# A change to a kernel

A Trainium2 kernel in raw Bass. Each change is traced through the code before it is run; then its result is given, and at the end why.

## The inputs

From the reference program:

~~~python
D_MODEL = 1024
BATCH = 1
SEQ = 512
DEPTH = 1
ROPE_THETA = 10000.0
NORM_EPS = 1e-6
Q_BLOCK = 128
DIFF_HEADS = 4
DIFF_HEAD_DIM = 64
DIFF_V_DIM = 2 * DIFF_HEAD_DIM
DIFF_WIDTH = DIFF_HEADS * DIFF_V_DIM
DIFF_QK_COLS = DIFF_HEADS * 2 * DIFF_HEAD_DIM
MLA_HEADS = 4
MLA_NOPE = 128
MLA_ROPE = 64
MLA_V = 128
MLA_Q_RANK = 384
MLA_KV_RANK = 256
MLA_WIDTH = MLA_HEADS * MLA_V
SPLIT_SIZES = (DIFF_QK_COLS, DIFF_QK_COLS, DIFF_WIDTH, DIFF_WIDTH,
               MLA_Q_RANK, MLA_KV_RANK, MLA_ROPE, MLA_WIDTH,
               D_MODEL, D_MODEL)
IN_COLS = sum(SPLIT_SIZES)
GRID_W = 64
CTX_LEN = 256
N_MIXERS = 2
N_HY_LAYERS = (DEPTH + N_MIXERS - 1) // N_MIXERS
N_ML_LAYERS = DEPTH // N_MIXERS
EPS = 1e-6
SHORT_W = 3
HY_EMB_BANDS = 16
HY_EMB_DIM = 1 + 2 * HY_EMB_BANDS
HY_FILTER_WIDTH = 64
HY_MAX_DECAY = math.log(1e-2) / 0.3
HY_MIN_DECAY = math.log(1e-2) / 1.5
ML_INNER = 2 * D_MODEL
ML_HEADS = 4
ML_HEAD_DIM = ML_INNER // ML_HEADS
ML_QKV_BLOCK = 4
def setup_inputs(seed=0):
    out = dict(first_inputs(seed))
    for name, value in second_inputs(seed + 1).items():
        if name != "x":
            out[name + "_2"] = value
    return out
def setup_inputs(seed=0):
    import zlib
    import numpy as np
    out = dict(_drawn_inputs(seed))
    spreads = {}
    factors = {'diff_lambda_q1': 8.0,
     'diff_lambda_k1': 5.835,
     'diff_lambda_q2': 200.0,
     'diff_lambda_k2': 2.683,
     'diff_subln': 4.235,
     'mla_q_norm': 8.0,
     'mla_kv_norm': 8.0,
     'mod_b_2': 3.383,
     'norm_g_2': 8.0,
     'final_g_2': 19.799,
     'hy_b_in_2': 8.0,
     'hy_sc_b_2': 8.0,
     'hy_f_b1_2': 8.0,
     'hy_f_b2_2': 7.698,
     'hy_f_b3_2': 7.082,
     'hy_freq_2': 8.0,
     'hy_b_out_2': 200.0,
     'ffn_conv_b_2': 59.027}
    for name, (base, spread) in spreads.items():
        noise = np.random.default_rng([zlib.crc32(name.encode()), seed]).standard_normal(out[name].shape)
        drawn = base * np.exp(spread * noise) if base else spread * noise
        out[name] = jnp.asarray(drawn.astype(out[name].dtype))
    for name, factor in factors.items():
        out[name] = (out[name] * factor).astype(out[name].dtype)
    return out
~~~

## The kernel

This version passes the check below. Parts that the changes do not touch are left out, as marked.

~~~python
from contextlib import ExitStack
import math
import numpy as np
import concourse.bass as bass
from concourse import mybir
F32 = mybir.dt.float32
BF16 = mybir.dt.bfloat16
F32R = mybir.dt.float32r
I32 = mybir.dt.int32
ALU = mybir.AluOpType
ACT = mybir.ActivationFunctionType
AX = mybir.AxisListType
P = 128
SEQ, D = 512, 1024
TT = SEQ // P
KD = D // P
NORM_EPS = 1e-6
HEADS = 4
HALF = 32
UNITS = 2 * HEADS
Q_RANK, KV_RANK = 384, 256
KQ, KKV = Q_RANK // P, KV_RANK // P
DIFF_SCALE = 64 ** -0.5
# ... lines 24 to 27 left out
ROWS, COLS = SEQ // 64, 64
# ... lines 29 to 31 left out
FW = 64
# ... lines 33 to 58 left out
for _name, _n in (("ident", P), ("norm_in", KD), ("norm_g1", KD), ("norm_g2", KD), ("q_norm", KQ), ("kv_norm", KKV),
                  ("hy_b_in", 24), ("hy_sc_w", 72), ("hy_sc_b", 24), ("conv_w", 9 * KF), ("conv_b", KF),
                  ("cond", KD), ("mod_b", 4 * KD), ("minus_t", TT), ("f_b", 3), ("freq", 1)):
    SMALL[_name] = slice(_at, _at + _n)
# ... lines 63 to 66 left out
for _name, _n in (("pos_emb", SEQ), ("f_w1", FW), ("f_w2", FW), ("f_w3", 2 * FW)):
    EARLY[_name] = slice(_at, _at + _n)
# ... lines 69 to 72 left out
for _name, _n in (("inv_freq", HALF), ("lam", 4 * 64), ("subln", P)):
    ROWED[_name] = slice(_at, _at + _n)
# ... lines 75 to 81 left out
C_DOWN = C_UP + KF // 2
DOWN_K = (8, 8, 6)
N_CHUNKS = C_DOWN + 2 * len(DOWN_K)
# ... lines 85 to 91 stand in the diff
def build_program(nc, x_d, pos_d, stream_d, mod_d, mod_b_d, small_d, early_d, rowed_d, masks_d,
                  tables_d, deltas_d, rows_d, spill_d, mod_spill_d, out_d):
    ctx = ExitStack()
    sems = {}
    def sem(name):
        if name not in sems:
            sems[name] = ctx.enter_context(nc.semaphore(name))
        return sems[name]
    with ctx:
# ... lines 101 to 119 left out
        hT = sb_twice("hT", [P, KD, SEQ])
        ring = sb_twice("ring", [P, RING, SLOT])
        mod_g = sb("mod_g", [P, 2, D])
        row = sb_twice("row", [P, D])
        small = sb("small", [P, N_SMALL])
        pos_sb = sb("pos_sb", [P, TT], I32)
        masks = sb("masks", [P, 2, P], BF16)
        stat = sb("stat", [P, 96])
        sums = sb("sums", [P, 64])
# ... lines 129 to 132 left out
        bank = [ctx.enter_context(nc.psum_tensor(f"bank{i}", [P, 512], F32))[:, :] for i in range(8)]
        def at(kb, n, tiles=None):
            ap = arena[:, int(kb * 256):int(kb * 256) + n]
            return ap if tiles is None else ap.rearrange("p (a b) -> p a b", a=tiles)
        ident = small[:, SMALL["ident"]]
        def sm(name, i, parts=P):
# ... lines 139 to 145 stand in the diff
        kn = at(32, 2048, HEADS)
        mv = at(40, 2048, TT)
        qrT = at(48, 1024, 2)
        krT = at(52, 512)
# ... lines 150 to 152 left out
        cqT = at(91, KQ * SEQ, KQ)
        ckv_low = at(65, KKV * SEQ, KKV)
        ckvT = at(71, KKV * SEQ, KKV)
        roped = [at(75, 2048, TT), at(83, 2048, TT)]
        kr2 = at(83, TT * P, TT)
        qr = at(85, 1024, TT)
# ... lines 159 to 169 left out
        o_sq = at(73, 512, TT)
        o_tok = [at(107, 512, TT), at(109, 512, TT)]
        sgd = at(91, KD * SEQ, KD)
        sgm = at(32, KD * SEQ, KD)
# ... lines 174 to 190 left out
        rope_tmp = row[:, SEQ:D]
# ... lines 192 to 216 left out
        x_low = x_sb[:].rearrange("p a (b c) -> p (a b) c", c=SEQ)
# ... lines 218 to 223 left out
        SS, RS, SS_L, RS_L, SS_H, RS_H, SS2, RS2 = 0, 4, 8, 16, 24, 32, 40, 44
        MHALF, ONE, NLAM, CSILU, RNORM = 64, 68, 69, 70, 78
        def st(c, n=1, parts=P):
            return stat[0:parts, c:c + n]
        def chunk(c):
            return ring[:, slot_of(c), :]
        def chunk_landed(eng, c, more=0):
# ... lines 231 to 240 left out
        FIRST_MGATE = len(pieces)
        pieces += [(C_MGATE, j, "fill_done", 4) for j in range(4)]
        FIRST_GATE = len(pieces)
# ... lines 244 to 290 left out
        def score_place(a, i):
            return ((2 + a, 384), (4, 256 * a), (2 + a, 0), (a, 0))[i]
# ... lines 293 to 297 left out
        NORM_BANK = (2, 3)
        N2_BANKS = (1, 2)
# ... lines 300 to 307 stand in the diff
            return {"n1": 1, "lat": 5, "x3_left": 21, "x3": 25, "x4_left": 29, "x4": 33}[name] + i
        def mod_sum(j):
            return mod_back[:, j * P:(j + 1) * P]
        cq_low = chunk(C_UQ)[:, KQ * UQ_W:KQ * UQ_W + KQ * SEQ].rearrange("p (k t) -> p k t", k=KQ)
# ... lines 312 to 319 left out
        def _(sp):
# ... lines 321 to 333 left out
            sp.dma_start(masks[:], masks_d.rearrange("p (a b) -> p a b", a=2)).then_inc(sem("constants_in"), 16)
# ... lines 335 to 344 left out
            with nc.sync.Fori(0, 7, 2) as past:
                for t in range(2):
                    c = C_UP + 2 + t
                    sp.wait_ge(sem("up_done"), 4 * past + 4 * (t + 1))
                    sp.dma_start(chunk(c), stream_d[past + c]).then_inc(sem(f"chunk_landed{slot_of(c)}"), 16)
# ... lines 350 to 356 left out
        def _(pe):
# ... lines 358 to 366 left out
            def product3(out, lefts, rights, start=True, stop=True, terms=((0, 0), (0, 1), (1, 0))):
                passes = [(part(l[i]), part(r[j])) for i, j in terms
                          for l, r in zip(lefts, rights)]
                for n, (l, r) in enumerate(passes):
                    ins = nc.tensor.matmul(out, l, r, start=start and n == 0, stop=stop and n == len(passes) - 1)
                return ins
# ... lines 373 to 376 left out
            def first_tiles(p, low_input, b0, name, tag, readers, turned, between=None, tile_end=None):
                turned(0)
                turned(1)
                for k in range(KD):
                    pe.wait_ge(sem(f"{tag}_high"), k + 1)
                    for i in range(PIECES):
                        low, high = piece_parts(p + i)
                        if k == 0:
                            pe.wait_ge(sem("piece_high"), p + i + 1)
# ... lines 386 to 391 left out
                for i in range(PIECES):
                    low, high = piece_parts(p + i)
                    pe.wait_ge(sem("piece_low"), p + i + 1)
# ... lines 395 to 402 left out
            def split_tile(p, low_input, b, name, out, count):
                pe.wait_ge(sem("piece_low"), p + 1)
                take(b, out, count)
                low, high = piece_parts(p)
                product3(bank[b], [(high[:, k, :], low[:, k, :]) for k in range(KD)],
                         [(hT[:, k, :], low_input[:, k, :]) for k in range(KD)]).then_inc(sem(name), 1)
# ... lines 409 to 421 left out
            def first_chunk():
                for k in range(KD):
                    pe.wait_ge(sem("n1_high"), k + 1)
                    if k % 2 == 0:
                        pe.wait_ge(sem("piece_high"), k // 2 + 1)
# ... lines 427 to 434 left out
                for q in range(PIECES):
                    pe.wait_ge(sem("piece_low"), q + 1)
                    pe.wait_ge(sem("input_split"), low_at("n1", 2 * q + 1))
                    low, high = piece_parts(q)
                    for m in range(TT):
                        tokens = slice(m * P, (m + 1) * P)
                        product3(bank[4 + m], [(hT[:, 2 * q + i, tokens], x_low[:, 2 * q + i, tokens]) for i in range(2)],
                                 [(high[:, i * 512:(i + 1) * 512], low[:, i * 512:(i + 1) * 512]) for i in range(2)],
                                 start=False, stop=q == PIECES - 1, terms=((0, 1), (1, 0))).then_inc(sem("in_done"), 1)
            def project_tokens(p, n_pieces, width, b0, name, held_by, inputs, high_part, low_part, by_tile=0,
                               between=None):
# ... lines 446 to 452 left out
                for q in range(n_pieces - by_tile):
                    pe.wait_ge(sem("piece_low"), p + q + 1)
# ... lines 455 to 461 left out
                if by_tile:
                    pe.wait_ge(sem("piece_low"), p + n_pieces)
# ... lines 464 to 501 left out
            pe.wait_ge(sem("piece_low"), FIRST_UQ + KQ)
            uq = [piece_parts(FIRST_UQ + k) for k in range(KQ)]
            for m in range(TT):
                tokens = slice(m * P, (m + 1) * P)
                take(4 + m, "qr_out", m + 1)
                product3(bank[4 + m][:, 0:256], [(cqT[:, k, tokens], cq_low[:, k, tokens]) for k in range(KQ)],
                         [two_parts(w, None, slice(512, 768)) for w in uq]).then_inc(sem("latq_done"), 1)
            for h in range(HEADS):
                take(4 + h, "qn_out", h + 1)
                product3(bank[4 + h], [two_parts(w, None, slice(h * P, (h + 1) * P)) for w in uq],
                         [(cqT[:, k, :], cq_low[:, k, :]) for k in range(KQ)]).then_inc(sem("latq_done"), 1)
            pe.wait_ge(sem("lat_low"), KQ + KKV)
            pe.wait_ge(sem("piece_low"), FIRST_UKV + 1)
            ukv = [piece_parts(FIRST_UKV + j) for j in range(2)]
            for h in range(HEADS):
                take(4 + h, "latk_out", h + 1)
                product3(bank[4 + h], [two_parts(ukv[0], k, slice(h * P, (h + 1) * P)) for k in range(KKV)],
                         [(ckvT[:, k, :], ckv_low[:, k, :]) for k in range(KKV)]).then_inc(sem("latk_done"), 1)
            pe.wait_ge(sem("qr_out"), TT)
            for b in range(2):
                take(b, "qrT_out", b + 1)
                turn(b, [qr[:, m, b * P:(b + 1) * P] for m in range(TT)]).then_inc(sem("qr_turned"), 1)
            pe.wait_ge(sem("piece_low"), FIRST_UKV + 2)
            for m in range(TT):
                tokens = slice(m * P, (m + 1) * P)
                take(4 + m, "latk_out", HEADS + m + 1)
                product3(bank[4 + m], [(ckvT[:, k, tokens], ckv_low[:, k, tokens]) for k in range(KKV)],
                         [two_parts(ukv[1], k, slice(0, 512)) for k in range(KKV)]).then_inc(sem("latk_done"), 1)
            pe.wait_ge(sem("constants_in"), 48)
            def scores(u):
# ... lines 532 to 538 stand in the diff
                    pe.wait_ge(sem("qrT_out"), 2)
# ... lines 540 to 567 stand in the diff
                    for k in range(KD):
# ... lines 569 to 582 stand in the diff
                    b = 5 + i % 2
                    pe.wait_ge(sem("probs_ready"), 4 * u + i + 1)
                    take(b, "pT_out", 4 * u + i + 1)
                    turn(b, [p1[:, OFF[i] + j * P:OFF[i] + (j + 1) * P] for j in range(i + 1)]).then_inc(sem("p_turned"), 1)
                def weigh(i):
                    pe.wait_ge(sem("pT_out"), 4 * u + i + 1)
                    v = mv if latent else dv
                    if i == 0:
                        take(7, "o_read", u + 1)
                    product(bank[7][:, i * P:(i + 1) * P],
                            [(pT[i % 2][:, j * P:(j + 1) * P], v[:, j, h * P:(h + 1) * P])
                             for j in range(i + 1)]).then_inc(sem("pv_done"), 1)
                turn_probs(0)
                turn_probs(1)
                weigh(0)
# ... lines 598 to 619 stand in the diff
                if i:
                    pe.wait_ge(sem("net_out"), i)
                else:
# ... lines 623 to 630 stand in the diff
                    net_layer(NET_AFTER.index(i), 4)
            for i in range(2 * KD):
                o = ((qT, kT), (qn, dv))[i // KD]
                d = i % KD
                if d == 0:
                    pe.wait_ge(sem("oT_low"), (HEADS, UNITS)[i // KD])
                if i % 2 == 0:
                    pe.wait_ge(sem("piece_low"), FIRST_PD + i // 2 + 1)
                low, high = piece_parts(FIRST_PD + i // 2)
                c = slice(i % 2 * P, (i % 2 + 1) * P)
                take(d, "merge_out", i + 1)
                product3(bank[d], [(high[:, k, c], low[:, k, c]) for k in range(HEADS)],
                         [(o[0][:, k, :], o[1][:, k, :]) for k in range(HEADS)]).then_inc(sem("merge_done"), 1)
            def modulation(j):
# ... lines 645 to 649 left out
                for c in range(j * KD, (j + 1) * KD):
                    ins = nc.tensor.matmul(bank[3][:, c:c + 1], mod_sum(c), st(ONE), start=True, stop=True)
                ins.then_inc(sem("modc_done"), 1)
                take(2, "modg_out", j + 1)
                nc.tensor.matmul(bank[2], ones_sq, mod_g[:, j // 2, (j % 2) * 512:(j % 2) * 512 + 512],
                                 start=True, stop=True).then_inc(sem("modg_done"), 1)
            def abs_norm(n):
# ... lines 657 to 659 left out
                nc.tensor.matmul(bank[b][0:1, :], st(ONE), abs_sum[n], start=True, stop=True).then_inc(sem("norm_done"), 1)
            def wo_tile(i):
                n, m = i // TT, i % TT
                p, tokens, out = FIRST_WO + PIECES * n, slice(m * P, (m + 1) * P), bank[i % 2]
                lefts, rights = [], []
# ... lines 665 to 670 left out
                if m == 0:
                    for k in range(KD):
                        if n == 0:
                            pe.wait_ge(sem("sgd_high"), k + 1)
                        if k % 2 == 0:
                            pe.wait_ge(sem("piece_high"), p + k // 2 + 1)
                        product3(out, lefts[k:k + 1], rights[k:k + 1], start=k == 0, stop=False, terms=((0, 0),))
                    for low_left in (n, 1 - n):
                        for k in range(KD):
                            if low_left and n == 0:
                                pe.wait_ge(sem("sgd_low"), k + 1)
                            if not low_left and k % 2 == 0:
                                pe.wait_ge(sem("piece_low"), p + k // 2 + 1)
# ... lines 684 to 686 left out
                elif m < TT - 1:
                    product3(out, lefts, rights).then_inc(sem("wo_done"), 1)
# ... lines 689 to 756 left out
            def turn_normed(tag, src, k, banks):
# ... lines 758 to 763 left out
                turn(b, [src[:, m, k * P:(k + 1) * P] for m in range(TT)]).then_inc(sem(f"{tag}_turned"), 1)
# ... lines 765 to 868 left out
            with nc.tensor.Fori(0, 2 * KF - first, 8) as done:
                for t in range(8):
                    i = first + t
                    pe.wait_ge(sem("piece_low"), done + (FIRST_UP + i + 1))
# ... lines 873 to 884 left out
        def _(act):
            def wait(name, count):
                act.wait_ge(sem(name), count)
            def copy(out, in_):
                return nc.scalar.activation(out, in_, ACT.Copy)
            def split_high(p, past=0):
# ... lines 891 to 894 left out
                if p >= PIECES:
                    name, count = piece_done(p - PIECES)
                    wait(name, 2 * past + count)
                low, high = piece_parts(p)
                copy(part(high), low).then_inc(sem("piece_high"), 1)
            squares = [0]
            def square(x, c, name, i, scratch=junk):
# ... lines 902 to 905 left out
                nc.scalar.activation(scratch[:, 0:x.shape[1]], x, ACT.Square, accum_out=st(c)).then_inc(sem("squares_done"), 1)
# ... lines 907 to 912 left out
            for k in range(KD):
                wait("n1_turned", k + 1)
                nc.scalar.activation(part(hT[:, k, :]), bank[k % 4], ACT.Identity, scale=sm("norm_in", k)).then_inc(sem("n1_high"), 1)
                if k in (1, 3):
                    split_high(2 + k // 2)
            nc.scalar.activation(st(CSILU, KD), small[:, SMALL["cond"]], ACT.Silu).then_inc(sem("cond_ready"), 1)
# ... lines 919 to 921 left out
            def net_out(i):
                wait("net_angle", i + 1)
                rows = slice(0, FW if i < 2 else P)
                nc.scalar.activation(net[0][rows, :], net[1][rows, :], ACT.Sin).then_inc(sem("net_out"), 1)
# ... lines 926 to 928 left out
            def input_out(i):
# ... lines 930 to 933 left out
                else:
                    c = LAT_W * (i // 4 - 3)
# ... lines 936 to 947 stand in the diff
            for p in range(4, 15):
                split_high(p)
# ... lines 950 to 974 left out
            for i in range(1 + KQ + KKV):
                wait("lat_turned", i + 1)
                b = bank[i % 4]
                if i == 0:
                    ins = copy(krT, b)
                elif i <= KQ:
                    ins = nc.scalar.activation(part(cqT[:, i - 1, :]), b, ACT.Identity, scale=sm("q_norm", i - 1))
                else:
                    ins = nc.scalar.activation(part(ckvT[:, i - 1 - KQ, :]), b, ACT.Identity, scale=sm("kv_norm", i - 1 - KQ))
                ins.then_inc(sem("lat_out"), 1)
            split_high(FIRST_UKV)
            for h in range(HEADS):
                wait("latq_done", TT + h + 1)
                nc.scalar.activation(qn[:, h, :], bank[4 + h], ACT.Identity, scale=-MLA_SCALE).then_inc(sem("qn_out"), 1)
            split_high(FIRST_UKV + 1)
            for h in range(HEADS):
                wait("latk_done", h + 1)
                copy(kn[:, h, :], bank[4 + h]).then_inc(sem("latk_out"), 1)
            for b in range(2):
                wait("qr_turned", b + 1)
                nc.scalar.activation(qrT[:, b, :], bank[b], ACT.Identity, scale=-MLA_SCALE).then_inc(sem("qrT_out"), 1)
            for m in range(TT):
                wait("latk_done", HEADS + m + 1)
                copy(mv[:, m, :], bank[4 + m]).then_inc(sem("latk_out"), 1)
                split_high(FIRST_MGATE + m)
            def exps(u):
# ... lines 1001 to 1007 stand in the diff
                        wait("probs_ready", 4 * u)
                    for i in range(TT):
                        b, c = score_place(a, i)
                        n = (i + 1) * P
                        p = (probs2 if a else probs1[u % 2])[:, OFF[i]:OFF[i] + n]
# ... lines 1013 to 1018 stand in the diff
            def probs_out(u):
                for i in range(TT):
# ... lines 1021 to 1025 left out
            def output_out(u):
                wait("o_turned", u + 1)
                high, whole = (qn, dv) if u >= HEADS else (qT, kT)
                copy(whole[:, u % HEADS, :], bank[6])
                copy(part(high[:, u % HEADS, :]), bank[6]).then_inc(sem("oT_out"), 1)
            exps(0)
            fill_out(0)
            for u in range(UNITS):
# ... lines 1034 to 1039 stand in the diff
                if u:
                    output_out(u - 1)
                if u >= 2:
                    split_high(FIRST_GATE + u - 2)
            act.dma_start(early, early_d).then_inc(sem("early_in"), 16)
            split_high(FIRST_GATE + 6)
            split_high(FIRST_GATE + 7)
            wait("mod_pool_done", MOD_POOL)
            for i in range(12):
                if i - 2 in NET_AFTER:
                    net_out(NET_AFTER.index(i - 2))
                split_high(FIRST_GATE + 8 + i)
                wait("gate_done", i + 1)
                dst = sgd[:, 4 + i, :] if i < 4 else sgm[:, i - 4, :]
                nc.scalar.activation(dst, bank[i % 4], ACT.Sigmoid).then_inc(sem("gate_out"), 1)
                if i == 2:
                    output_out(UNITS - 1)
                    nc.scalar.activation(sgd[:, 0:4, :], sgd[:, 0:4, :], ACT.Sigmoid).then_inc(sem("sgd_ready"), 1)
            act.dma_start(norm_row, rows_d[0:1, :].partition_broadcast(P).rearrange("p a d -> p (a d)")).then_inc(sem("norm_row_in"), 16)
            wait("o_ready", UNITS)
            wait("mod_spilled", 16 * MOD_POOL // 2)
            act.dma_start(bias_row, rows_d[3:4, :]).then_inc(sem("filter_rows_in"), 16)
            wait("gate_done", 12)
# ... lines 1063 to 1085 left out
            def decay_out(i):
# ... lines 1087 to 1089 left out
                nc.scalar.activation(decay[i % 2], deltas[:, n * 512:n * 512 + 512], ACT.Exp,
                                     scale=sm("minus_t", t)).then_inc(sem("decay_ready"), 1)
# ... lines 1092 to 1101 left out
            def modg_copy(j):
                wait("modg_done", j + 1)
                copy(mod_g[:, j // 2, (j % 2) * 512:(j % 2) * 512 + 512], bank[2]).then_inc(sem("modg_out"), 1)
# ... lines 1105 to 1151 left out
            def high_out(tag, s, banks):
                for k in range(KD):
                    wait(f"{tag}_turned", k + 1)
                    nc.scalar.activation(part(hT[:, k, :]), bank[banks[k % len(banks)]], ACT.Identity,
                                         scale=modc[:, (2 * s + 1) * KD + k:(2 * s + 1) * KD + k + 1],
# ... lines 1157 to 1163 left out
            def hy_out(dst, b, tile, name):
                nc.scalar.activation(dst, bank[b], ACT.Identity, scale=sm("hy_sc_w", 24 + tile),
                                     bias=hy_mid[:, tile:tile + 1]).then_inc(sem(name), 1)
                nc.scalar.activation(bank[b], bank[b], ACT.Identity, bias=sm("hy_b_in", tile)).then_inc(sem(name), 1)
# ... lines 1168 to 1243 left out
            def up_step(j, past=0):
                split_high(FIRST_UP + 2 * j + 4, past)
                if j >= 2:
                    wait("hid_out", past + (j - 1))
                    copy(part(hid_highs)[:, past + (j - 2), :], hid[:, past + (j - 2), :]).then_inc(sem("hid_high"), 1)
# ... lines 1249 to 1251 left out
            def silu(j, past=0):
                wait("conv_done", past + j)
# ... lines 1254 to 1267 left out
            def store_left(m):
                wait("x_rs", 2 * TT + m + 1)
                nc.scalar.activation(out_tok[m][:, 0:512], out_tok[m][:, 0:512], ACT.Copy, scale=st(RS_L + m)).then_inc(sem("y_left"), 1)
# ... lines 1271 to 1282 left out
        def _(pool):
            steps = [0]
            def wait(name, count):
                pool.wait_ge(sem(name), count)
            def link(ins):
                steps[0] += 1
                ins.then_inc(sem("pool_step"), 1)
                pool.wait_ge(sem("pool_step"), steps[0])
            def rsqrt(dst, src, n, width, name):
                link(nc.gpsimd.tensor_scalar(st(dst, n), st(src, n), 1.0 / width, NORM_EPS, ALU.mult, ALU.add))
                nc.gpsimd.tensor_tensor(st(dst, n), st(dst, n), st(MHALF, n), ALU.pow).then_inc(sem(name), 1)
# ... lines 1294 to 1296 left out
            def rsqrt_sum(dst, src, left, name):
                link(nc.gpsimd.tensor_scalar(st(dst), st(src), 1.0 / D, st(left), ALU.mult, ALU.add))
                nc.gpsimd.tensor_tensor(st(dst), st(dst), st(MHALF), ALU.pow).then_inc(sem(name), 1)
            link(nc.gpsimd.memset(st(MHALF, 4), -0.5))
            nc.gpsimd.memset(st(ONE), 1.0).then_inc(sem("one_ready"), 1)
# ... lines 1302 to 1307 left out
            def load_dve(j):
                if j == 0:
                    wait("pT_out", 4 * UNITS)
                    wait("pv_done", 4 * UNITS)
                elif j == 1:
                    wait("o_ready", UNITS)
# ... lines 1314 to 1321 left out
            def head_roots(h):
                wait("o_ss", h + 1)
                rsqrt(RS_H + 4 * (h % 2), SS_H + 4 * (h % 2), 4, P, "roots")
# ... lines 1325 to 1328 left out
            cb = st(CSILU, KD).unsqueeze(2).broadcast_to([P, KD, C])
            for j in range(MOD_POOL):
# ... lines 1331 to 1344 left out
                if j == ROOTS_AFTER[0]:
                    latent_roots()
# ... lines 1347 to 1353 stand in the diff
            load_dve(1)
            wait("o_turned", UNITS)
# ... lines 1356 to 1360 left out
            def split_low(p, past=0):
                wait("piece_high", past + (p + 1))
                subtract(*piece_parts(p)).then_inc(sem("piece_low"), 1)
# ... lines 1364 to 1424 left out
            def up_step(j, past=0):
                split_low(FIRST_UP + 2 * j + 4, 2 * past)
                if j >= 2:
                    wait("hid_high", past + (j - 1))
# ... lines 1429 to 1434 left out
            with nc.gpsimd.Fori(0, 13, 4) as past:
                for t in range(4):
                    up_step(2 + t, past)
# ... lines 1438 to 1448 left out
        def _(dve):
            steps = [0]
            V = nc.vector
            def wait(name, count):
                dve.wait_ge(sem(name), count)
            def link(ins):
                steps[0] += 1
                ins.then_inc(sem("dve_step"), 1)
                dve.wait_ge(sem("dve_step"), steps[0])
            def split_low(p):
                wait("piece_high", p + 1)
                low, high = piece_parts(p)
                V.tensor_tensor(part(low), low, part(high), ALU.subtract).then_inc(sem("piece_low"), 1)
            def wrap(r, a, k, quarter):
# ... lines 1463 to 1466 left out
                link(V.scalar_tensor_tensor(out=r, in0=k, scalar=-PI_2, in1=r, op0=ALU.mult, op1=ALU.add))
                link(V.scalar_tensor_tensor(out=r, in0=k, scalar=-PI_3, in1=r, op0=ALU.mult, op1=ALU.add))
# ... lines 1469 to 1476 stand in the diff
            split_low(0)
            for k in range(KD):
                wait("n1_high", k + 1)
                V.scalar_tensor_tensor(out=part(x_low[:, k, :]), in0=bank[k % 4], scalar=sm("norm_in", k), in1=part(hT[:, k, :]),
# ... lines 1481 to 1490 left out
            for i, t in enumerate((sin_t, cos_t)):
                wrap(t, ang, rope_tmp[:, 0:128], i).then_inc(sem("angle_ready"), 1)
# ... lines 1493 to 1496 left out
            prod = rope_tmp[:, 0:128].rearrange("p (a c) -> p a c", a=2)
            link(V.tensor_tensor(prod, lam[:, :, 0, :], lam[:, :, 1, :], ALU.mult))
            V.tensor_reduce(sums[:, 62:64], prod, AX.X, ALU.add).then_inc(sem("lambda_sums"), 1)
# ... lines 1500 to 1509 left out
            def mod_chunk(j):
                C = MOD_DVE_COLS
                wait(f"modw_in{j % 2}", 16 * (MOD_POOL // 2 + j // 2 + 1))
                acc = mod_g[:].rearrange("p a b -> p (a b)")[:, j * C:(j + 1) * C]
                w = modw_dve[j % 2]
                for k in range(KD):
                    ins = V.scalar_tensor_tensor(out=acc, in0=w[:, k, :], scalar=st(CSILU + k), in1=acc, op0=ALU.mult, op1=ALU.add)
                    if k < KD - 1:
                        link(ins)
                ins.then_inc(sem("mod_dve_done"), 1)
# ... lines 1520 to 1533 stand in the diff
                def angles(t):
                    return t.rearrange("p (m one c) -> p m one c", m=TT, one=1)
                src, out = by_pair(lat[:, :, 640:704]), by_pair(kr2[:, :, 0:64])
                t4 = rope_tmp[:, 0:TT * 64].rearrange("p (m two c) -> p m two c", m=TT, two=2)
                V.tensor_tensor(t4[:, :, 0:1], src[:, :, 1:2], angles(nsin_t), ALU.mult)
                link(V.tensor_tensor(t4[:, :, 1:2], src[:, :, 0:1], angles(sin_t), ALU.mult))
                link(V.tensor_tensor(out, src, angles(cos_t).broadcast_to([P, TT, 2, HALF]), ALU.mult))
# ... lines 1541 to 1545 left out
            for i in range(8):
                wait("in_done", in_done_at(i))
                wait("rope_out", i) if i else wait("lambda_sums", 1)
                rope_tile(roped[i // 4][:, i % 4, :], in_bank(i), i % 4, 8).then_inc(sem("rope_out"), 1)
# ... lines 1550 to 1554 left out
            link(V.tensor_scalar(st(NLAM), sums[:, 61:62], sums[:, 60:61], LAMBDA_INIT, ALU.subtract, ALU.subtract))
# ... lines 1556 to 1559 left out
            for s, (a, n) in enumerate(((0, Q_RANK), (Q_RANK, KV_RANK))):
                for m in range(TT):
                    ins = V.tensor_scalar(lat[:, m, a:a + n], lat[:, m, a:a + n], st(RS_L + 4 * s + m), None, ALU.mult)
# ... lines 1563 to 1569 left out
                V.scalar_tensor_tensor(out=part(low[:, k, :]), in0=bank[(i + 1) % 4], scalar=norm, in1=part(high[:, k, :]),
                                       op0=ALU.mult, op1=ALU.subtract).then_inc(sem("lat_low"), 1)
            for m in range(TT):
# ... lines 1573 to 1579 stand in the diff
            sub = rowed[:, ROWED["subln"]].unsqueeze(1).broadcast_to([P, HEADS, P])
            for m in range(TT):
                g = dgate[:, m, :].rearrange("p (h c) -> p h c", h=HEADS)
                V.scalar_tensor_tensor(out=g, in0=g, scalar=1.0 - LAMBDA_INIT, in1=sub, op0=ALU.mult,
                                       op1=ALU.mult).then_inc(sem("dgate_ready"), 1)
            for p in range(FIRST_MGATE, FIRST_GATE):
                split_low(p)
# ... lines 1587 to 1593 stand in the diff
                    return V.tensor_reduce(sums[:, o:o + 1], bank[b][:, c:c + (i + 1) * P], AX.X, ALU.min)
                for i in range(TT):
                    ins = maximum(0, i)
                if not latent:
                    ins = maximum(1, 1)
                ins.then_inc(sem("neg_max"), 1)
                if not latent:
                    for i in (0, 2, 3):
                        ins = maximum(1, i)
                    ins.then_inc(sem("neg_max"), 1)
            def combine(u):
# ... lines 1605 to 1613 left out
                link(V.tensor_scalar(weighted, sums[:, base + 8:base + 12], st(NLAM), None, ALU.mult))
# ... lines 1615 to 1617 left out
                for i in range(TT):
                    s = slice(OFF[i], OFF[i] + (i + 1) * P)
                    V.scalar_tensor_tensor(out=probs1[u % 2][:, s], in0=probs2[:, s], scalar=ratio[:, i:i + 1],
                                           in1=probs1[u % 2][:, s], op0=ALU.mult, op1=ALU.add).then_inc(sem("probs_ready"), 1)
            def output(u):
                base = 32 * (u % 2)
                o = o_tok[u % 2]
                wait("pv_done", 4 * u + 4)
                if u >= 2:
# ... lines 1627 to 1639 stand in the diff
                    link(V.tensor_tensor(o, o, r, ALU.mult))
                    g = dgate
# ... lines 1642 to 1645 left out
            def split_output(u):
                high, low = ((qn, dv) if u >= HEADS else (qT, kT))
# ... lines 1648 to 1652 left out
            for u in range(UNITS):
                if u + 1 < UNITS:
# ... lines 1655 to 1658 left out
                if u + 1 < UNITS:
                    combine(u + 1)
                if u >= 2:
                    split_output(u - 2)
                    split_low(FIRST_GATE + u - 2)
            gate_output(UNITS - 1)
            split_output(UNITS - 2)
            wait("mod_b_in", 16)
            wait("cond_ready", 1)
            for p in range(FIRST_GATE + 6, FIRST_PD + 4):
                split_low(p)
                if p == FIRST_GATE + 9:
                    split_output(UNITS - 1)
# ... lines 1672 to 1677 left out
            wait("gate_out", 12)
# ... lines 1679 to 1748 left out
            def scale_n2(m):
                wait("x2_rs", m + 1)
                wait("x2_ready", m + 1)
                V.tensor_scalar(x_norm[:, m, :], x_sb[:, m, :], st(RS2 + m), None, ALU.mult).then_inc(sem("n2_scaled"), 1)
# ... lines 1753 to 1802 left out
            def halves(ap):
# ... lines 1804 to 1823 left out
            def pointwise(c, beside):
# ... lines 1825 to 1840 left out
                groups = step(V.tensor_tensor(u[:, 1], u[:, 1], bf[:, 0], ALU.add))
# ... lines 1842 to 1923 left out
            V.reciprocal(st(RNORM, KD), bank[2][:, 0:KD]).then_inc(sem("rnorm_read"), 1)
# ... lines 1925 to 1951 left out
            for i in range(2 * TT + 1):
# ... lines 1953 to 1959 left out
                if i > TT:
# ... lines 1961 to 1963 left out
                    V.tensor_scalar(x_norm[:, m, :], x_sb[:, m, :], st(RS + m), None, ALU.mult).then_inc(sem("n3_scaled"), 1)
            input_full("n3", 1, N3_BANKS, hT_low)
            input_low("n3", hT_low)
            def conv_step(j, past=0):
                wait("up_done", 2 * past + (2 * j + 1))
                if j >= 2:
                    wait("hid_out", past + (j - 1))
                out = conv[j % 2].rearrange("p (r c) -> p r c", c=COLS)
                src = bank[2 * j % 8].rearrange("p (r c) -> p r c", c=COLS)
                for t, (dr, dc) in enumerate(TAPS):
# ... lines 1974 to 1977 left out
                    else:
                        dve.wait_ge(sem("tap_added"), 8 * past + (8 * j + t))
# ... lines 1980 to 1984 left out
            def gate_step(j, past=0):
                wait("silu_out", past + (j + 1))
                wait("up_done", 2 * past + (2 * j + 2))
                V.tensor_tensor(hid[:, past + j, :], conv[j % 2], bank[(2 * j + 1) % 8], ALU.mult).then_inc(sem("hid_out"), 1)
# ... lines 1989 to 1996 left out
            for i in range(2 * TT + 1):
# ... lines 1998 to 2007 left out
                if i > TT:
                    m = i - TT - 1
                    wait("x_rs", 2 * TT + m + 1)
                    V.tensor_scalar(out_tok[m][:, 512:D], out_tok[m][:, 512:D], st(RS_L + m), None, ALU.mult).then_inc(sem("y_ready"), 1)
# ... lines 2012 to 2026 left out
    both = np.stack([np.cos(angle), np.sin(angle)])
# ... lines 2028 to 2033 left out
def kernel(**inputs):
# ... lines 2035 to 2063 left out
    for half in (0, FW):
        stream[C_FOUT, half:half + FW, 0:2 * D] = a["hy_f_wout_2"][0]
    hy = a["hy_w_in_2"][0]
    for c in range(4):
        tiles = [8 + 2 * c, 16 + 2 * c, 9 + 2 * c, 17 + 2 * c]
# ... lines 2069 to 2104 left out
    for half in (0, FW):
# ... lines 2106 to 2113 left out
    masks = np.zeros((P, 2, P), f32)
    masks[:, 0, :] = np.eye(P)
    masks[:, 1, :] = np.where(np.arange(P)[None, :] > np.arange(P)[:, None], MASKED, 0.0)
    rows = np.stack([a["norm_final"], a["hy_b_out_2"][0], a["final_g_2"], a["hy_bias_2"][0]])
# ... lines 2118 to 2132 left out
~~~

## The check

Each version is built for the chip and then run in the instruction-level simulator with its race detector on. The run must end, and the outputs must be finite and agree with the reference within bounds. A version can fail by a data race, a semaphore race, a deadlock, NaN or inf, wrong values, a read of memory that it has not written, or a refusal by the build. The simulator fills memory that was never written with NaN and refuses most reads of bytes that still belong to an earlier tile. The race detector takes semaphore waits and drains, with what follows from them, as order. Queue order serves between TensorE's matmuls and transposes, except in the row-tile case below; on another engine it does not order a compute instruction's write after an earlier compute instruction's read, whatever the distance. It also counts as data races, when nothing orders them, two engines on one PSUM bank and 32-partition quadrant, reads included; two matmuls from different row tiles of one tiling mode into one bank and quadrant; and two Pool instructions in which different Q7 cores both read or both write the same 16 partitions, the cores being counted from each operand's start partition. A wait on an engine's compute instruction covers its earlier compute instructions. Most reads of SBUF or PSUM bytes last written under another tensor's name are refused, padding included.

## Change 1, to the kernel above

~~~diff
--- before.py
+++ after.py
@@ -85,7 +85,7 @@
 BY_TOKENS = (C_DQ, C_DK, C_DV, C_LAT0, C_LAT1, C_DGATE, C_MGATE, C_WO0, C_WO1, C_HYO, C_HYO + 1)
 LAT_W = (Q_RANK + KV_RANK + 2 * HALF) // 2
 PIECE = SLOT // 4
-NET_AFTER = (2, 4, 6)
+NET_AFTER = (2, 4, 7)
 PIECES = 4
 def slot_of(c):
     return RING - 1 if c == C_FOUT else (c if c < C_FOUT else c - 1) % (RING - 1)
@@ -139,7 +139,6 @@
             c = SMALL[name].start + i
             return small[0:parts, c:c + 1]
         qT = at(0, 2048, HEADS)
-        q_map = [qT, mod_g[:].rearrange("p a (b c) -> p (a b) c", c=SEQ)]
         kT = at(8, 2048, HEADS)
         dv = at(16, 2048, TT)
         qn = at(24, 2048, HEADS)
@@ -300,8 +299,11 @@
         N3_BANKS = (4, 5, 6, 7)
         def exps_before(u):
             return 8 * min(u, HEADS) + 4 * max(u - HEADS, 0)
-        def scores_at(u):
+        def maxima_at(u):
             return 2 * u + 2 if u < HEADS else 2 * HEADS + u - HEADS + 1
+        def key_half(h, i):
+            at_head = h if i % 2 == 0 else (h - 1) % HEADS
+            return at_head // 2, slice(at_head % 2 * 64, at_head % 2 * 64 + 64)
         def squares_at(name, i):
             if name in ("x1", "x2"):
                 return 13 + 2 * i + (name == "x2")
@@ -532,7 +534,6 @@
                 latent, h = u >= HEADS, u % HEADS
                 if u == 0:
                     pe.wait_ge(sem("qk_out"), 8)
-                    pe.wait_ge(sem("q_cleared"), 2)
                 if u == HEADS:
                     pe.wait_ge(sem("latk_out"), 2 * HEADS)
                     pe.wait_ge(sem("qn_out"), HEADS)
@@ -540,28 +541,30 @@
                 done = exps_before(u + 1)
                 for b in range(5):
                     take(b, "exp_out", done)
-                for a in range(1 if latent else 2):
-                    for i in (0, 2, 3, 1):
-                        if a == 1 and i == 1:
-                            pe.wait_ge(sem("scores_done"), 2 * u + 1)
-                        b, c = score_place(a, i)
-                        n = (i + 1) * P
-                        out = bank[b][:, c:c + n]
-                        q = slice(i * P, (i + 1) * P)
-                        if latent:
-                            half = slice(64 * (h % 2), 64 * (h % 2) + 64)
-                            nc.tensor.matmul(out, qn[:, h, q], kn[:, h, 0:n], start=True, stop=False)
-                            nc.tensor.matmul(out, qrT[half, h // 2, q], krT[half, 0:n], start=False, stop=False)
-                        else:
-                            nc.tensor.matmul(out, q_map[a][:, h, q], kT[:, h, 0:n], start=True, stop=False)
-                        ins = nc.tensor.matmul(bank[b][:, c + i * P:c + n], masks[:, 0, :], masks[:, 1, :],
-                                               start=False, stop=True)
-                    ins.then_inc(sem("scores_done"), 1)
+                halves = [(0, 3), (1, 1), (1, 3), (0, 2), (1, 2), (0, 1), (1, 0), (0, 0)]
+                tiles = [(0, 3), (0, 2), (0, 1), (0, 0)] if latent else halves
+                def place(a, i):
+                    b, c = score_place(a, i)
+                    return bank[b][:, c:c + (i + 1) * P], slice(i * P, (i + 1) * P), slice(0, (i + 1) * P)
+                for a, i in tiles:
+                    out, q, keys = place(a, i)
+                    if latent:
+                        pair, half = key_half(h, i)
+                        nc.tensor.matmul(out, qrT[half, pair, q], krT[half, keys], start=True, stop=False)
+                    else:
+                        half = slice(64 * a, 64 * a + 64)
+                        nc.tensor.matmul(out, qT[half, h, q], kT[half, h, keys], start=True, stop=False)
+                for a, i in tiles:
+                    out, q, keys = place(a, i)
+                    if latent:
+                        nc.tensor.matmul(out, qn[:, h, q], kn[:, h, keys], start=False, stop=False)
+                    ins = nc.tensor.matmul(out[:, q], masks[:, 0, :], masks[:, 1, :], start=False, stop=True)
+                ins.then_inc(sem("scores_done"), 1)
             def fill(u):
                 b = 5
                 take(b, "fill_out", u + 1)
                 if u < 4:
-                    pe.wait_ge(sem("piece_low"), FIRST_MGATE + 4)
+                    pe.wait_ge(sem("piece_high"), FIRST_MGATE + 4)
                     tokens = slice(u * P, (u + 1) * P)
                     lefts = [(hT[:, k, tokens], x_low[:, k, tokens]) for k in range(KD)]
                     rights = []
@@ -569,14 +572,16 @@
                         low, high = piece_parts(FIRST_MGATE + k // 2)
                         c = slice(512 * (k % 2), 512 * (k % 2) + 512)
                         rights.append((high[:, c], low[:, c]))
-                    ins = product3(bank[b], lefts, rights)
+                    product3(bank[b], lefts, rights, stop=False, terms=((0, 0), (1, 0)))
+                    pe.wait_ge(sem("piece_low"), FIRST_MGATE + 4)
+                    ins = product3(bank[b], lefts, rights, start=False, terms=((0, 1),))
                 else:
                     pe.wait_ge(sem("piece_low"), FIRST_GATE + u - 4 + 1)
                     low, high = piece_parts(FIRST_GATE + u - 4)
                     ins = product3(bank[b], [(high[:, k, :], low[:, k, :]) for k in range(KD)],
                                    [(hT[:, k, :], x_low[:, k, :]) for k in range(KD)])
                 ins.then_inc(sem("fill_done"), 1)
-            def values(u):
+            def values(u, between=None):
                 latent, h = u >= HEADS, u % HEADS
                 p1 = probs1[u % 2]
                 def turn_probs(i):
@@ -598,22 +603,26 @@
                 turn_probs(2)
                 weigh(1)
                 turn_probs(3)
+                if between:
+                    between()
                 weigh(2)
                 weigh(3)
             def turn_output(u):
                 pe.wait_ge(sem("o_ready"), u + 1)
                 take(6, "oT_out", u + 1)
                 turn(6, [o_tok[u % 2][:, m, :] for m in range(TT)]).then_inc(sem("o_turned"), 1)
+            def gate_tile(i):
+                split_tile(FIRST_GATE + 4 + i, x_low, i % 4, "gate_done", "gate_out", i + 1)
             scores(0)
             fill(0)
-            for u in range(UNITS):
-                if u + 1 < UNITS:
-                    scores(u + 1)
+            for u in range(UNITS - 1):
+                scores(u + 1)
                 values(u)
-                if u + 1 < UNITS:
-                    fill(u + 1)
+                fill(u + 1)
                 if u:
                     turn_output(u - 1)
+            values(UNITS - 1, lambda: gate_tile(0))
+            turn_output(UNITS - 2)
             def net_layer(i, b):
                 take(b, "net_read", i + 1)
                 w = early[0:(EMB, FW, FW)[i], EARLY[f"f_w{i + 1}"]]
@@ -623,8 +632,8 @@
                     pe.wait_ge(sem("early_in"), 16)
                 x = early[0:EMB, EARLY["pos_emb"]] if i == 0 else net[0][0:FW, :]
                 nc.tensor.matmul(bank[b][0:w.shape[1], :], w, x, start=True, stop=True).then_inc(sem("net_done"), 1)
-            for i in range(12):
-                split_tile(FIRST_GATE + 4 + i, x_low, i % 4, "gate_done", "gate_out", i + 1)
+            for i in range(1, 12):
+                gate_tile(i)
                 if i == 2:
                     turn_output(UNITS - 1)
                 if i in NET_AFTER:
@@ -936,12 +945,8 @@
                     copy(lat[:, m, c:c + LAT_W], in_bank(i)[:, 0:LAT_W]).then_inc(sem("in_out"), 1)
             def qk_out(i):
                 wait("qk_turned", i + 1)
-                if i == 0:
-                    wait("q_cleared", 2)
                 if i < 4:
-                    for a in range(2):
-                        rows = slice(64 * a, 64 * a + 64)
-                        ins = nc.scalar.activation(q_map[a][rows, i, :], bank[i][rows, :], ACT.Identity, scale=-DIFF_SCALE)
+                    ins = nc.scalar.activation(qT[:, i, :], bank[i], ACT.Identity, scale=-DIFF_SCALE)
                 else:
                     ins = copy(kT[:, i - 4, :], bank[i - 4])
                 ins.then_inc(sem("qk_out"), 1)
@@ -1001,7 +1006,7 @@
                 latent = u >= HEADS
                 base = 32 * (u % 2)
                 for a in range(1 if latent else 2):
-                    wait("neg_max", scores_at(u) - (not latent and a == 0))
+                    wait("neg_max", maxima_at(u) - (not latent and a == 0))
                     if a == 0 and u >= 2:
                         wait("p_turned", 4 * (u - 1))
                     if a == 1 and u >= 1:
@@ -1013,6 +1018,14 @@
                         nc.scalar.activation(p, bank[b][:, c:c + n], ACT.Exp, bias=sums[:, base + 4 * a + i:base + 4 * a + i + 1],
                                              scale=-1.0,
                                              accum_out=sums[:, base + 8 + 4 * a + i:base + 9 + 4 * a + i]).then_inc(sem("exp_out"), 1)
+            def output_squares(u):
+                o, c = o_tok[u % 2], SS_H + 4 * (u % 2)
+                wait("o_read", u + 1)
+                if u:
+                    wait("o_ss", u)
+                for m in range(TT):
+                    ins = nc.scalar.activation(o_sq[:, m, :], o[:, m, :], ACT.Square, accum_out=st(c + m))
+                ins.then_inc(sem("o_ss"), 1)
             def fill_out(u):
                 wait("fill_done", u + 1)
                 copy(mgate[:, u, :] if u < 4 else sgd[:, u - 4, :], bank[5]).then_inc(sem("fill_out"), 1)
@@ -1034,6 +1047,8 @@
                 probs_out(u)
                 if u + 1 < UNITS:
                     exps(u + 1)
+                    if u < HEADS:
+                        output_squares(u)
                     fill_out(u + 1)
                 if u == 3:
                     nc.scalar.activation(mgate, mgate, ACT.Silu).then_inc(sem("mgate_ready"), 1)
@@ -1347,7 +1362,6 @@
                 for h in range(HEADS):
                     if j == ROOTS_AFTER[1 + h]:
                         head_roots(h)
-            wait("scores_done", 2 * HEADS)
             link(nc.gpsimd.memset(mod_g[:], 0.0))
             pool.dma_start(mod_g[0:1, :, :].rearrange("p a b -> p (a b)"), mod_b_d).then_inc(sem("mod_b_in"), 16)
             load_dve(0)
@@ -1469,8 +1483,6 @@
                 if quarter:
                     link(V.tensor_scalar(r, r, math.pi / 2, None, ALU.add))
                 return V.tensor_scalar(r, r, PI_BELOW, -PI_BELOW, ALU.min, ALU.max)
-            V.memset(q_map[0][64:P, :, :], 0.0).then_inc(sem("q_cleared"), 1)
-            V.memset(q_map[1][0:64, :, :], 0.0).then_inc(sem("q_cleared"), 1)
             for m in range(TT):
                 wait("roots", m + 1)
                 V.tensor_scalar(x1_norm[:, m, :], x_sb[:, m, :], st(RS + m), None, ALU.mult).then_inc(sem("n1_scaled"), 1)
@@ -1520,14 +1532,17 @@
             def table(t, m, groups, halves):
                 v = t[:, m * HALF:(m + 1) * HALF]
                 return v.unsqueeze(1).broadcast_to([P, groups * halves, HALF])
-            def rope_tile(out, src, m, groups):
+            def rope_tile(out, src, m, groups, past=0):
                 o3 = src.rearrange("p (g c) -> p g c", c=HALF)
                 t3 = rope_tmp[:, 0:groups * 64].rearrange("p (g two c) -> p two g c", two=2, c=HALF)
                 s4 = src.rearrange("p (g two c) -> p two g c", two=2, c=HALF)
                 V.tensor_tensor(t3[:, 0], s4[:, 1], table(nsin_t, m, groups, 1), ALU.mult)
                 link(V.tensor_tensor(t3[:, 1], s4[:, 0], table(sin_t, m, groups, 1), ALU.mult))
                 link(V.tensor_tensor(o3, o3, table(cos_t, m, groups, 2), ALU.mult))
-                return V.tensor_tensor(out, src, rope_tmp[:, 0:groups * 64], ALU.add)
+                n = groups * 64
+                if past:
+                    V.tensor_tensor(out[:, n - past:n], src[:, 0:past], rope_tmp[:, 0:past], ALU.add)
+                return V.tensor_tensor(out[:, 0:n - past], src[:, past:n], rope_tmp[:, past:n], ALU.add)
             def rope_key():
                 def by_pair(t):
                     return t.rearrange("p m (two c) -> p m two c", two=2)
@@ -1573,7 +1588,7 @@
                 wait("latq_done", m + 1)
                 if m:
                     wait("qr_out", m)
-                rope_tile(qr[:, m, :], bank[4 + m][:, 0:256], m, 4).then_inc(sem("qr_out"), 1)
+                rope_tile(qr[:, m, :], bank[4 + m][:, 0:256], m, 4, 64 * (m % 2)).then_inc(sem("qr_out"), 1)
             split_low(FIRST_UKV)
             split_low(FIRST_UKV + 1)
             wait("dgate_out", TT)
@@ -1587,7 +1602,7 @@
             def maxima(u):
                 latent = u >= HEADS
                 base, maps = 32 * (u % 2), 1 if latent else 2
-                wait("scores_done", scores_at(u))
+                wait("scores_done", u + 1)
                 def maximum(a, i):
                     b, c = score_place(a, i)
                     o = base + 4 * a + i
@@ -1627,13 +1642,9 @@
                     wait("o_turned", u - 1)
                 r1 = sums[:, base + 24:base + 28].unsqueeze(2).broadcast_to([P, TT, P])
                 V.tensor_tensor(o, bank[7].rearrange("p (a b) -> p a b", a=TT), r1, ALU.mult).then_inc(sem("o_read"), 1)
-                wait("o_read", u + 1)
-                if u < HEADS:
-                    link(V.tensor_tensor(o_sq, o, o, ALU.mult))
-                    c = SS_H + 4 * (u % 2)
-                    V.tensor_reduce(st(c, 4), o_sq, AX.X, ALU.add).then_inc(sem("o_ss"), 1)
             def gate_output(u):
                 h, o = u % HEADS, o_tok[u % 2]
+                wait("o_read", u + 1)
                 if u < HEADS:
                     wait("roots", TT + 2 + u + 1)
                     r = st(RS_H + 4 * (u % 2), 4).unsqueeze(2).broadcast_to([P, TT, P])
~~~

### Trace

1. The hunks in order.
- `NET_AFTER` (2,4,6) becomes (2,4,7): places PE `net_layer` on bank 4 and ACT `net_out`.
- `q_map` goes; `mod_g` no longer holds queries.
- `scores_at` is renamed `maxima_at`; `key_half` is new.
- PE drops its `q_cleared` wait.
- `scores`: 64-partition matmuls on `qT`/`kT`, all `start=True` matmuls first, masks after; one `scores_done` per unit; banks 0 to 4.
- `fill`: first wait on `piece_high`, the group in bank 5 split around a `piece_low` wait.
- `values` gains `between`; `gate_tile(0)` (bank 0) moves into the last `values`; the gate loop starts at 1.
- `qk_out` writes `qT` on all 128 partitions.
- `exps` uses `maxima_at`.
- ACT gains `output_squares` (`o_tok`, `o_sq`, `st(SS_H..)`, `o_ss`) and calls it.
- Pool drops `wait("scores_done", 2 * HEADS)` before the `mod_g` memset.
- DVE drops two memsets.
- `rope_tile` gains `past`; `qr` rotates by 64 columns for odd m.
- `maxima` waits for `scores_done >= u + 1`.
- DVE squares go; `wait("o_read", u + 1)` moves to `gate_output`.

2. `score_place(a, i)` as (bank, column, width).
- a=0: i0 (2, 384, 128); i1 (4, 0, 256); i2 (2, 0, 384); i3 (0, 0, 512).
- a=1: i0 (3, 384, 128); i1 (4, 256, 256); i2 (3, 0, 384); i3 (1, 0, 512).
Bank 4 is shared by (0,1) and (1,1), bank 2 by (0,2) and (0,0), bank 3 by (1,2) and (1,0).

3. Row tiles in the first loop, u=0. `half = slice(64 * a, 64 * a + 64)`, so the a=0 operands start at partition 0 and the a=1 operands at 64, both 64 deep. The Trainium skill, "TensorE: Matmul & The Clock Gate", says the row position follows the operands' start partition, so these are two row tiles of one tiling mode. Each writes 128 output partitions, all four quadrants. The order of `halves`:
- 1: (0,3), row 0, bank 0.
- 2: (1,1), row 64, bank 4.
- 3: (1,3), row 64, bank 1.
- 4: (0,2), row 0, bank 2.
- 5: (1,2), row 64, bank 3.
- 6: (0,1), row 0, bank 4.
- 7: (1,0), row 64, bank 3.
- 8: (0,0), row 0, bank 2.
Is anything ordering matmul 2 before matmul 6? The loop body holds only `nc.tensor.matmul(out, qT[half, h, q], kT[half, h, keys], start=True, stop=False)`: no increment, no wait. The waits before the loop (`qk_out`, `take(b, "exp_out", done)`) precede both. The old code carried `if a == 1 and i == 1: pe.wait_ge(sem("scores_done"), 2 * u + 1)` at exactly the shared bank, and it is removed. The Trainium skill, "PSUM — Partial Sum Buffer", says different row tiles may not reach one bank at the same time and that software must synchronise them; disjoint columns do not help. The check withholds queue order across row tiles and names this pair as a race. Three matmuls of distance are no wait. Matmuls 2 and 6 are an unordered pair on bank 4 in every diff unit, beginning at u=0.

4. Written-bits in the same loop. Is a group still open when a second `start=True` hits its bank? The same PSUM page says such a matmul clears the bits of the whole bank on the quadrants it writes, and a later matmul without it overwrites where bits are clear. Matmul 6 clears (1,1), matmul 7 clears (1,2), matmul 8 clears (0,2). In the second loop the mask matmul `out[:, q]` has `start=False`. For (1,1) it lands on bank 4 columns 384:512 with bits clear and replaces the diagonal scores with the mask alone; likewise columns 256:384 of banks 3 and 2. For latent units, (0,0) clears (0,2) in bank 2, so `qn`·`kn` overwrites the rope term over columns 0:384. Whether the builder maps `start` otherwise is not printed; by the stated rule these give wrong values, issued after matmul 6.

5. Latent rotation. For odd m, `past` = 64, n = 256: `out[:, 192:256]` gets head 0, `out[:, 0:192]` gets heads 1 to 3, so head h sits at position (h-1) % 4, as `key_half` computes. h=0, i=1: position 3, pair 1, rows 64:128. h=1, i=1: position 0, pair 0, rows 0:64. Bank 2 holds i=2 and i=0, both even, so one row tile. `krT[64:128]` was already read for odd h, and `krT` is copied whole. The two adds write disjoint columns, both follow `link` on the cos product, and `qr_out` rides on the later one. The rotation is consistent.

6. Semaphore counts. `scores_done` now reaches u+1 after unit u, ending at 8, matching `maxima`. `neg_max` still rises twice per diff unit and once per latent: u=0 waits 1 then 2, u=3 waits 7 then 8, u=7 waits 12. `q_cleared` loses both increments and both printed waits. These agree.

7. Pool memset of `mod_g`. The removed wait guarded PE reads of `q_map[1]`, which are gone. The next printed users, `mod_chunk`, follow `wait("mod_b_in", 16)`, whose DMA follows the linked memset. Other uses of `mod_g` may lie in left-out lines.

8. `fill`, u<4. Terms (0,0),(1,0) use `rights[..][0]`, the high part, and `x_low`; they follow `piece_high >= FIRST_MGATE + 4`. Term (0,1) follows the `piece_low` wait. DVE `split_low` meanwhile rewrites only `low`. One `start`, one `stop`, and no other bank-5 matmul between them: sound.

9. `output_squares`. ACT reads `o` after `o_read >= u + 1`; `wait("o_ss", u)` orders the rewrite of `o_sq`. DVE rewrites `o` in `gate_output` after `roots`, which Pool gives after `wait("o_ss", h + 1)`. `st(SS_H + 4*(u%2))` is reused at u+2; `o_read` u+3 comes from `output(u+2)`, after `o_turned >= u + 1`, hence `o_ready`, hence `roots`. A cycle? `output(u)` needs `pv_done` 4u+4, which needs `probs_out(u)`, already issued on ACT; DVE's `maxima(u+1)` needs only PE `scores(u+1)`. PE `fill(u+1)` takes bank 5 on earlier counts. Other users of the bytes at `at(73, 512)` and part of the DVE loop order are left out.

10. `gate_tile(0)` in `values(7)`. It waits for `piece_low >= FIRST_GATE + 5`, issued by DVE at u=6. Bank 0 was read by `exps(7)`; `probs_ready` 4u+i+1 has been waited for up to 32, and the body of `take` and the latent part of `combine` are left out. `NET_AFTER` = 7: PE issues `net_layer(2)` after tile 7, ACT runs `net_out(2)` at i=9, before `gate_done` 10. No cycle in the printed lines.

11. Weighing. Two faults arise in `scores(0)`. The cleared bits of step 4 spoil values. The row-tile pair on bank 4 of step 3 has no ordering on any schedule and is issued earlier than the first spoiled mask matmul. The forecast is a data race reported on bank 4 at matmul (0,1) of the first `scores`, with wrong values behind it.

Verdict before the run: it fails with a data race (chance of passing: 5 in 100).

### Result

The version failed with a data race.

~~~text
PsumBankConflict: PSUM bank conflict (core 0): PE WRITE(bank4) and the earlier PE WRITE(bank4) both use PSUM bank 4, partitions 0-31, and nothing orders them: the earlier instruction is PE instruction #794 and engine PE is only synchronized with PE instructions through #774. PSUM collision: two Tensor Engine matmuls from different row tiles (stationary operands at SBUF partitions 64 and 0, tiling mode 64x128) write the same PSUM bank quadrant (partitions 0-127 and 0-127) without ordering. The PE array runs different row tiles of one tiling mode concurrently; on trn2 this is NRT error 1004 (PSUM_COLLISION) at 4 or more fp32 columns per matmul and silently wrong sums at 1-2 columns.
Prior Instruction I-1092 :  PE Matmult out=[dt.float32@bank4_set+256:[[512, 128], [1, 256]]] in=[dt.float32@arena_set+1820672:[[28416, 64], [1, 256]], dt.float32@arena_set+1818752:[[28416, 64], [1, 128]]] start_tensor_calc=True stop_tensor_calc=False tile_size=(64, 128) tile_position=(64, 0) 
Current Instruction I-1096 :  PE Matmult out=[dt.float32@bank4_set:[[512, 128], [1, 256]]] in=[dt.float32@arena_set+2048:[[28416, 64], [1, 256]], dt.float32@arena_set+128:[[28416, 64], [1, 128]]] start_tensor_calc=True stop_tensor_calc=False tile_size=(64, 128) tile_position=(0, 0) 
~~~

## Trying a fix

Step 3 found it: I-1092 is (1,1), tile_position (64, 0), and I-1096 is (0,1), position (0, 0), both on bank4. The repair must order them, here by a semaphore wait, and, for step 4, close each bank's first group before the second starts; two rounds per unit, with that wait in the differential units, do both.

~~~diff
--- before.py
+++ after.py
@@ -542,22 +542,27 @@
                 for b in range(5):
                     take(b, "exp_out", done)
-                halves = [(0, 3), (1, 1), (1, 3), (0, 2), (1, 2), (0, 1), (1, 0), (0, 0)]
-                tiles = [(0, 3), (0, 2), (0, 1), (0, 0)] if latent else halves
+                halves = [[(0, 3), (1, 1), (1, 3), (0, 2), (1, 2)], [(0, 1), (1, 0), (0, 0)]]
+                rounds = [[(0, 3), (0, 2), (0, 1)], [(0, 0)]] if latent else halves
                 def place(a, i):
                     b, c = score_place(a, i)
                     return bank[b][:, c:c + (i + 1) * P], slice(i * P, (i + 1) * P), slice(0, (i + 1) * P)
-                for a, i in tiles:
-                    out, q, keys = place(a, i)
-                    if latent:
-                        pair, half = key_half(h, i)
-                        nc.tensor.matmul(out, qrT[half, pair, q], krT[half, keys], start=True, stop=False)
-                    else:
-                        half = slice(64 * a, 64 * a + 64)
-                        nc.tensor.matmul(out, qT[half, h, q], kT[half, h, keys], start=True, stop=False)
-                for a, i in tiles:
-                    out, q, keys = place(a, i)
-                    if latent:
-                        nc.tensor.matmul(out, qn[:, h, q], kn[:, h, keys], start=False, stop=False)
-                    ins = nc.tensor.matmul(out[:, q], masks[:, 0, :], masks[:, 1, :], start=False, stop=True)
+                for tiles in rounds:
+                    if tiles[0] == (0, 1):
+                        pe.wait_ge(sem("bank4_half"), u + 1)
+                    for a, i in tiles:
+                        out, q, keys = place(a, i)
+                        if latent:
+                            pair, half = key_half(h, i)
+                            nc.tensor.matmul(out, qrT[half, pair, q], krT[half, keys], start=True, stop=False)
+                        else:
+                            half = slice(64 * a, 64 * a + 64)
+                            nc.tensor.matmul(out, qT[half, h, q], kT[half, h, keys], start=True, stop=False)
+                    for a, i in tiles:
+                        out, q, keys = place(a, i)
+                        if latent:
+                            nc.tensor.matmul(out, qn[:, h, q], kn[:, h, keys], start=False, stop=False)
+                        ins = nc.tensor.matmul(out[:, q], masks[:, 0, :], masks[:, 1, :], start=False, stop=True)
+                        if (a, i) == (1, 1):
+                            ins.then_inc(sem("bank4_half"), 1)
                 ins.then_inc(sem("scores_done"), 1)
             def fill(u):
~~~

The wait on the mask matmul of (1,1) covers its 64-row matmul, so (0,1) starts on bank 4 afterwards. Each round holds one tile per bank, and its masks close the groups before another `start=True`. Banks 2 and 3 keep one row tile each. `bank4_half` counts u + 1 for the four differential units; `scores_done` is unchanged. What remains is a fault hidden so far, likeliest in the moved squares or the split `fill`. Chance of passing: 77 in 100.

The patched version passed the check.

The run confirms that the race is gone and the values agree within bounds; the patched version was not run on a chip. The patch cures the fault. It gives up the single pass of all `start=True` matmuls: three in a differential unit, and one in a latent unit, now follow the first round's masks. "must ... close each bank's first group" is too strong: `start=True` on only the first matmul into each bank also meets the rule. No run tested the rounds alone.

## Why change 1 failed

The rule comes from the message and the Trainium skill, "PSUM — Partial Sum Buffer", which agree: different row tiles of one tiling mode writing one bank and quadrant need software ordering. The old kernel's diff matmuls were 128 partitions deep through `q_map`, so queue order served; it also waited on `scores_done` before (1,1). A chip would be exposed too, at 256 fp32 columns per matmul (not run).

The trace in hindsight. Step 3 decided it: it listed the eight tiles and named matmuls 2 and 6 on bank 4, and the run bore it out. The run stopped before the mask matmuls of step 4. The patched version takes its fault away as well, by closing each group before the next `start=True` in its bank, so the wrong values were never seen in a run. Steps 7, 9 and 10 rested partly on left-out lines (other uses of `mod_g`, the bytes at `at(73, 512)`, the body of `take`); the patched version leaves those changes untouched, which settles them for the check only.

To carry over. When a 128-deep matmul is split into 64-partition row tiles, list bank and row position for every matmul, and find a completion wait or an explicit drain between any two from different row tiles of one tiling mode that share a bank and quadrant. When groups share a bank and quadrant, close each before the next `start=True`; or, if they are interleaved on disjoint columns, the PSUM page has two idioms for the written bits on the chip: only the first matmul there carries `start=True`, or, on trn2 only, the region is set to zero first and no matmul carries it.
